# A change to a kernel

A Trainium2 kernel in raw Bass. Each change is traced through the code before it is run; then its result is given, and at the end why.

## The inputs

From the reference program:

~~~python
D_MODEL = 1024
BATCH = 1
SEQ = 1024
DEPTH = 1
HEAD = 64
RMS_EPS = 1e-6
A_WIDTH = D_MODEL
A_HEADS = A_WIDTH // HEAD
DECAY_LORA = 64
ICL_LORA = 64
GATE_LORA = 128
VRES_LORA = 32
A_COLS = 3 * A_WIDTH + DECAY_LORA + ICL_LORA + GATE_LORA
A_SPLITS = (A_WIDTH, 2 * A_WIDTH, 3 * A_WIDTH, 3 * A_WIDTH + DECAY_LORA, 3 * A_WIDTH + DECAY_LORA + ICL_LORA)
GN_EPS = 64e-5
DILATION_GROUPS = ((128, 1), (512, 4), (2048, 16))
B_HEADS_PER_GROUP = 4
B_HEADS = B_HEADS_PER_GROUP * len(DILATION_GROUPS)
B_WIDTH = B_HEADS * HEAD
B_OUT = B_HEADS_PER_GROUP * HEAD
B_COLS = 3 * B_WIDTH
DIL_BLOCK = 128
ROPE_THETA = 10000.0
C_WIDTH = D_MODEL
C_GROUPS = 8
C_CHUNK = 128
C_COLS = 2 * C_WIDTH
LN_EPS = 1e-5
N_BRANCHES = 3
GATE_COLS = N_BRANCHES * D_MODEL
IN_COLS = A_COLS + B_COLS + C_COLS + GATE_COLS
IN_SPLITS = (A_COLS, A_COLS + B_COLS, A_COLS + B_COLS + C_COLS)
N_GROUPS = 4
EXPERTS_PER_GROUP = 8
N_EXPERTS = N_GROUPS * EXPERTS_PER_GROUP
TOP_K = 2
~~~

The reference program's inputs, by name, type and shape:

~~~text
x: float32 [1, 1024, 1024]
norm_mix: float32 [1, 1024]
w_in: float32 [1, 1024, 10752]
mu_a: float32 [1, 3328]
w_decay0: float32 [1, 1024]
w_decay2: float32 [1, 64, 1024]
a0: float32 [1, 1024]
a2: float32 [1, 64, 1024]
g2: float32 [1, 128, 1024]
k_k: float32 [1, 1024]
k_a: float32 [1, 1024]
r_k: float32 [1, 16, 64]
lnx_w: float32 [1, 1024]
lnx_b: float32 [1, 1024]
vres_mu: float32 [0, 32]
vres_w1: float32 [0, 1024, 32]
vres_w2: float32 [0, 32, 1024]
vres_b: float32 [0, 1024]
sgu_ln_w: float32 [1, 1024]
sgu_ln_b: float32 [1, 1024]
sgu_ws: float32 [1, 8, 128, 128]
sgu_bs: float32 [1, 8, 128]
gate_b: float32 [1, 3, 1024]
w_pa: float32 [1, 1024, 1024]
w_pb: float32 [1, 256, 1024]
w_pc: float32 [1, 1024, 1024]
w_out: float32 [1, 1024, 1024]
norm_ffn: float32 [1, 1024]
router_grp: float32 [1, 1024, 4]
router_grp_b: float32 [1, 4]
router_exp: float32 [1, 1024, 32]
router_exp_b: float32 [1, 32]
moe_w1: float32 [1, 32, 1024, 512]
moe_w3: float32 [1, 32, 1024, 512]
moe_w2: float32 [1, 32, 512, 1024]
norm_final: float32 [1024]
~~~

## The kernel

This version passes the check below. Parts that the changes do not touch are left out, as marked.

~~~python
from contextlib import ExitStack
import concourse.bass as bass
from concourse import mybir
import numpy as np
F32 = mybir.dt.float32
I32 = mybir.dt.int32
U32 = mybir.dt.uint32
U8 = mybir.dt.uint8
ALU = mybir.AluOpType
ACT = mybir.ActivationFunctionType
AX = mybir.AxisListType
ds = bass.ds
# ... lines 13 to 20 left out
PAIRS = A_WIDTH // P
CH = 64
# ... lines 23 to 30 left out
LEAD_UNITS = 2
LAST_WINDOW = LEAD_UNITS + 2 * (PAIRS - 1)
WIDE_UNITS = (*range(LEAD_UNITS), LAST_WINDOW, SIDE_UNITS - 1)
# ... lines 34 to 148 left out
    def after(self, name, i=0):
# ... lines 150 to 260 left out
def phase_rwkv(nc, x, table_rows, w_in, w_decay2, a2, g2, cd, hT, table, ident, ya_d, z_channel, z_token, blocks_g, blocks_t, blocks_n, w0, spare_w, w0_in):
    marks = []
    with ExitStack() as ctx:
        k = Kit(nc, "rwkv", ctx, marks)
        J = NCH // 2
        NG = 2
        GJ = J // NG
        M = 2 * J
        GM = M // NG
# ... lines 270 to 282 left out
        kx, v, icl, pw, pinv, kk, sq, Y, y_out = (
            k.sb(n, [P, T]) for n in ("k", "v", "icl", "pw", "pinv", "kk", "sq", "Y", "y_out"))
        sig, Bh, Kh, cs = pinv, kk, sq, pw
# ... lines 286 to 288 left out
        G = k.sb("G", [P, M, 2, CH])
        Tt = k.sb("Tt", [P, M, CH])
        Nt = k.sb("Nt", [P, M, CH])
        Xf = k.sb("Xf", [P, GM, CH])
        ET = k.sb("ET", [P, 2, GJ, CH])
        RH = k.sb("RH", [P, 2, GJ, CH])
        LY = k.sb("LY", [P, 2, 2, GJ, CH])
        Sf = k.sb("Sf", [P, 2, CH])
# ... lines 297 to 307 left out
        scr = LY[:, :, :, :, :].rearrange("p c y j n -> p (c y j n)")
        pp = k.ps("pp", [P, 8, HALF])
# ... lines 310 to 320 left out
        side_copied = k.sem("side_copied")
        side_dve = k.sem("side_dve")
# ... lines 323 to 336 left out
        PM = sems("pe", "w a v kk rk g var gram turn Z0 X4 T4 N4 X5 N5 UT ER LY S Y")
        PA = sems("act", "k r v sig icl sq P Pinv root yroot yq TT Z0 U LY")
        PV = sems("dve", "kadd kk cs ka kf radd rk2 vadd kmax rp kn kt pl Kh rt at b bt Bh bonus G UP step nb "
                         "Xf T4 N4 N5 diag E RH S0 Sf Y vm vc Yv Yp Yn Yl Yb Yg")
# ... lines 341 to 350 left out
        def units(b):
            return pp[:, b, :].rearrange("p (m n) -> p m n", n=CH)
        def half(ap, h):
            return ap[:, h * HALF:(h + 1) * HALF]
# ... lines 355 to 367 left out
            return SIDE_WIDE if u in WIDE_UNITS else SIDE_NARROW
        def side_product(u, name):
            return SIDE_STEPS * u + side_order(u).index(name)
        def side_bank(u, name):
            if u in WIDE_UNITS:
                return {"M2": 2, "M3": 2, "M5": 4}.get(name, 7)
            return 2 if name == "M3" else 7
        def copied(u, name):
            return 4 * u + ("x", "e1", "e2", "C21").index(name) + 1
        def dve_steps(u):
            return ("S1", "S3", "S2", "S4", "C11", "F", "C22", "C12")
        def summed(u, name):
            return sum(len(dve_steps(i)) for i in range(u)) + dve_steps(u).index(name) + 1
        PAIR_ORDER = ("M2", "M1", "M6", "M7", "M4", "M5", "M3")
# ... lines 382 to 387 stand in the diff
            return 4 * p + ("x", "e1", "e2", "C21").index(name) + 1
        def pair_added(p, name):
            return 3 * p + ("C11", "C22", "C12").index(name) + 1
        def pair_corner(tile, lower):
            return wt[1 - tile][:, HK * lower:HK * lower + HK, :]
        def pair_sum(i):
            return (Tt, Tt, Nt)[i][:, M // 2 * (i % 2):M // 2 * (i % 2) + M // 2, :].rearrange("p m n -> p (m n)").rearrange("p (k n) -> p k n", k=HK)
        def stage_product(p):
            return SIDE_STEPS * (LEAD_UNITS + 2 * p) if p + 1 < PAIRS else SIDE_STEPS * (LAST_WINDOW + 1)
        def stage_unit(p, g):
            return stage_product(p) // SIDE_STEPS + g
        def raw_of(u):
            return flat[:, 0:KT * 2 * P].rearrange("p (k n) -> p k n", k=KT) if u == 1 else side_raw[:, :, :]
        def corner(u, tile, lower):
# ... lines 402 to 447 left out
        spare = G[:, :, :, :].rearrange("p m a n -> p (m a n)")
# ... lines 449 to 452 left out
        def _(sp):
# ... lines 454 to 462 left out
            for p in range(PAIRS):
# ... lines 464 to 474 left out
                sp.wait_ge(PV["G"], 4 * p + 4)
                for b in range(2 * BLOCKS):
                    rows, cols = b * GRID, b % BLOCKS * GRID
                    sp.dma_start(blocks_g[b * M:(b + 1) * M, :, :].rearrange("m s t -> s m t"),
                                 G[rows:rows + GRID, :, 0, cols:cols + GRID]).then_inc(diag_out, 16)
# ... lines 480 to 491 left out
                for src, dst in ((blocks_t, Tt), (blocks_n, Nt)):
# ... lines 493 to 503 left out
                for g in range(NG):
                    next_side(stage_unit(p, g) + 1)
# ... lines 506 to 513 left out
        def _(pe):
# ... lines 515 to 519 left out
            def across(bank, lhsT, rhs, h):
                return pe.matmul(pp[:, bank, :], lhsT, half(rhs, h), start=True, stop=True)
            for j in range(2):
                lora_down(pe, j, 1, range(KT))
            pe.wait_ge(const_in, 6 * 16)
            B11, B21, B22 = hT[:, 0:HK, 0:HALF], hT[:, HK:KT, 0:HALF], hT[:, HK:KT, HALF:T]
            def factors(u, name):
                s1, s2, s3, s4 = sums_of(u)
                return {"M1": (corner(u, 0, 0), B11), "M2": (corner(u, 0, 1), B21), "M3": (s4, B22), "M4": (corner(u, 1, 1), T4),
                        "M5": (s1, T1), "M6": (s2, T2), "M7": (s3, T3)}[name]
            def ready(u, name):
                wide = u in WIDE_UNITS
                if name == side_order(u)[0]:
                    raw_landed(pe, u)
# ... lines 534 to 540 stand in the diff
                    if u == 0:
                        pe.wait_ge(PA["icl"], 2)
                    if u == 1:
                        pe.wait_ge(side_dve, summed(0, "C12"))
                    if u == LAST_WINDOW:
                        pe.wait_ge(PV["UP"], 8 * PAIRS)
                        pe.wait_ge(PV["G"], 4 * PAIRS)
                if name == "M6":
                    pe.wait_ge(side_dve, summed(u, "S4" if wide else "C11"))
                    if wide:
                        pe.wait_ge(side_copied, copied(u, "x"))
                    if u == 0:
                        pe.wait_ge(tsums, 4)
                if name == "M5" and wide and u == 1:
                    pe.wait_ge(side_dve, summed(0, "C22"))
                if name == "M5" and not wide:
                    pe.wait_ge(side_copied, copied(u, "C21"))
                if name == "M7":
                    pe.wait_ge(side_copied, copied(u, "e1"))
                if name == "M4":
                    pe.wait_ge(side_copied, copied(u, "e2"))
                if name == "M3":
                    pe.wait_ge(side_dve, summed(u, "C11"))
# ... lines 564 to 584 left out
            def side(n):
                for _ in range(n):
                    next(sides)
            def gap(p, g, i):
                if i or g or p + 1 == PAIRS:
                    side(4)
            def paired(p, name):
# ... lines 592 to 616 left out
                if name == "M3":
                    pe.wait_ge(pair_dve, pair_added(p, "C22"))
                fresh = name in ("M2", "M1", "M5")
                for c in range(HK):
                    mm = pe.matmul(pp[:, PAIR_BANK[name], :], left[:, c, :], right[:, c, :], start=fresh and c == 0, stop=c == HK - 1,
                                   skip_group_check=True)
                mm.then_inc(pair_mm, 1)
            def lora_wa(p):
                pe.wait_ge(lw_in[0], 16 * p + 16)
                pe.wait_ge(lw_in[1], 16 * p + 16)
                for h in range(2):
                    for j, bank, name in ((0, h, "w"), (1, RATE_BANK[h], "a")):
                        rows = slice(j * CH, (j + 1) * CH)
                        pe.matmul(pp[:, bank, :], lw[rows, j, :], half(lo[rows, 0, :], h), start=True, stop=True).then_inc(PM[name], 1)
            def head_sums(banks, crossed):
                for r, c, h in ((0, 0, 0), (1, 1, 0), (0, 1, 1), (1, 0, 1)):
                    rows = slice(r * CH, (r + 1) * CH)
                    mm = pe.matmul(pp[c * CH:(c + 1) * CH, banks[h], :], one_bd[rows, rows], half(crossed[rows], h), start=True, stop=True)
# ... lines 635 to 644 stand in the diff
                    pe.wait_ge(pair_copied, pair_copy(p, "C21"))
                else:
                    pe.wait_ge(pair_dve, pair_added(p, "C12"))
                project(V_BANK[h], wt[2], h).then_inc(PM["v"], 1)
            def sum_rk(p):
                pe.wait_ge(PV["rk2"], 3 * p + 3)
                pe.wait_ge(PA["v"], 4 * p + 4)
                head_sums(V_BANK, rn).then_inc(PM["rk"], 1)
            def lora_g(p, banks=(5, 6)):
                pe.wait_ge(lw_in[2], 16 * p + 16)
                if p + 2 < PAIRS:
                    pe.wait_ge(PV["bonus"], 2 * p + 6)
                elif p + 1 < PAIRS:
                    pe.wait_ge(PV["Yg"], 2 * p)
                for h in range(2):
                    across(banks[h], lw[:, 2, :], lo[:, 1, :], h).then_inc(PM["g"], 1)
            def sum_var(p, banks=(0, 1)):
                pe.wait_ge(PA["yq"], 3 * p + 3)
                if p + 2 < PAIRS:
                    pe.wait_ge(PA["sig"], 2 * (p + 2) + 2)
                if p + 1 == PAIRS:
                    pe.wait_ge(PV["Yg"], 2 * p)
                head_sums(banks, y_out).then_inc(PM["var"], 1)
            def grams(p, jj):
# ... lines 669 to 671 left out
                if 4 * p + jj >= 2:
                    pe.wait_ge(PV["UP"], 2 * (4 * p + jj - 1))
                    pe.wait_ge(PV["G"], 4 * p + jj - 1)
                if jj == 0 and p:
                    pe.wait_ge(PV["Y"], 2 * p)
                if jj == 1:
                    pe.wait_ge(side_dve, summed(LEAD_UNITS + 2 * p - 1, "C12"))
                for j in (2 * jj, 2 * jj + 1):
                    for b, x in enumerate((icl, kx)):
                        for h, c2 in ((0, 0), (1, 1), (0, 1), (1, 0)):
                            rows, tok = slice(h * CH, (h + 1) * CH), slice((2 * j + c2) * CH, (2 * j + c2 + 1) * CH)
                            col = (j % 2) * 256 + b * P
                            out = pp[c2 * CH:(c2 + 1) * CH, 2 * (jj % 2) + h, col:col + P]
                            mm = pe.matmul(out.rearrange("p (a t) -> p a t", a=2), x[rows, tok], RA[rows, lo_i:lo_i + 2, tok],
                                           start=True, stop=True)
                mm.then_inc(PM["gram"], 1)
            def turn(p, j):
                if j == 0:
                    pe.wait_ge(PV["Kh"], p + 1)
                    pe.wait_ge(PV["Bh"], p + 1)
                    pe.wait_ge(PV["vadd"], p + 1)
                    if p:
# ... lines 694 to 701 stand in the diff
                    pe.wait_ge(PA["TT"], 8 * p + j - 1)
                for a, x in enumerate((at, Kh, v, Bh)):
                    mm = pe.transpose(pp[:, turn_bank(j), a * P:(a + 1) * P], x[:, j * P:(j + 1) * P], ident[:, :])
                mm.then_inc(PM["turn"], 1)
            def by_half(bank, m, lhsT, rhs, n=CH):
                for c2 in range(2):
                    rows = slice(c2 * CH, (c2 + 1) * CH)
                    mm = pe.matmul(bank[rows, m, 0:n], lhsT[rows], rhs[rows], start=True, stop=True)
                return mm
            def z0(p, g):
                pe.wait_ge(PV["G"], 4 * p + 4)
                pe.wait_ge(PV["vc"], p + 1)
                if g:
                    pe.wait_ge(PA["Z0"], 2 * p + 1)
                else:
                    pe.wait_ge(PV["UP"], 8 * p + 8)
                for m in range(GM):
                    mm = by_half(units(3), m, G[:, g * GM + m, 1, :], TT[:, g * GM + m, 3, :])
                mm.then_inc(PM["Z0"], 1)
            def chunks(p, g):
                n = 2 * p + g
                ms = range(g * GM, (g + 1) * GM)
                if g == 0:
# ... lines 725 to 739 stand in the diff
                pe.wait_ge(PV["Xf"], 2 * n + 1)
                if n:
                    pe.wait_ge(PV["Y"], n)
                    pe.wait_ge(PA["LY"], n)
                for m in ms:
                    mm = by_half(units(1), m % GM, Nt[:, m, :], Xf[:, m % GM, :])
# ... lines 746 to 751 stand in the diff
                gap(p, g, 1)
                pe.wait_ge(PV["T4"], n + 1)
                for m in ms:
                    mm = by_half(units(0), m % GM, G[:, m, 0, :], Tt[:, m, :])
                mm.then_inc(PM["X5"], 1)
                if g == 0 and p:
                    lora_g(p - 1)
                gap(p, g, 2)
                pe.wait_ge(PV["Xf"], 2 * n + 2)
                pe.wait_ge(PV["N4"], n + 1)
                for m in ms:
                    mm = by_half(units(2), m % GM, Xf[:, m % GM, :], Nt[:, m, :])
                mm.then_inc(PM["N5"], 1)
                gap(p, g, 3)
                pe.wait_ge(PV["N5"], n + 1)
                pe.wait_ge(PA["Z0"], 2 * p + 2)
                if n:
                    pe.wait_ge(PV["Sf"], 8 * n)
                for m in ms:
                    wide = pp[:, 3 + m % GM // 4, :].rearrange("p (m n) -> p m n", n=P)
                    mm = by_half(wide, m % 4, Nt[:, m, :], TT[:, m, 0:2, :].rearrange("p a n -> p (a n)"), P)
# ... lines 773 to 775 left out
                for j in range(g * GJ, (g + 1) * GJ):
                    for h, c2 in ((0, 0), (1, 1), (0, 1), (1, 0)):
                        m, rows = mindex(j, h), slice(c2 * CH, (c2 + 1) * CH)
                        col = (j % GJ) * P
                        mm = pe.matmul(pp[h * CH:(h + 1) * CH, c2, col:col + P].rearrange("p (a t) -> p a t", a=2),
                                       TT[rows, m, 1, :], TT[rows, m, 4:6, :], start=True, stop=True)
                mm.then_inc(PM["ER"], 1)
                for y in range(2):
                    for j in range(g * GJ, (g + 1) * GJ):
                        for step in range(2):
                            for h, c2 in ((0, 0), (1, 1), (0, 1), (1, 0)):
                                m, rows = mindex(j, h), slice(c2 * CH, (c2 + 1) * CH)
                                col = y * GJ * CH + (j % GJ) * CH
                                out = pp[h * CH:(h + 1) * CH, 2 + c2, col:col + CH]
                                if y == 0:
                                    pair = ((4, 0), (2, 3))[step]
                                else:
                                    pair = ((0, 5), (3, 6))[step]
                                mm = pe.matmul(out, TT[rows, m, pair[0], :], TT[rows, m, pair[1], :],
                                               start=step == 0, stop=step == 1)
                mm.then_inc(PM["LY"], 1)
                gap(p, g, 5)
                pe.wait_ge(PV["RH"], n + 1)
                pe.wait_ge(PA["LY"], n + 1)
                if g == 0:
                    pe.wait_ge(PV["S0"], p + 1)
                for i in range(2 * GJ):
                    c = 8 * g + i
                    j, c2 = i // 2, i % 2
                    if i or g:
# ... lines 806 to 812 stand in the diff
                        mm = pe.matmul(pp[rows, 1, c2 * 256 + j * CH:c2 * 256 + (j + 1) * CH], Sf[rows, c % 2, :], RH[rows, c2, j, :],
# ... lines 814 to 820 stand in the diff
            pe.wait_ge(lora_dve, 5)
            lora_wa(0)
            paired(0, "M7")
            for name in ("M4", "M5"):
                paired(0, name)
            side(4)
            paired(0, "M3")
            project_v(0, 0)
            sum_kk(0)
            project_v(0, 1)
            side(12)
            sum_rk(0)
            side(4 * SIDE_STEPS * LEAD_UNITS - 16)
            for p in range(PAIRS):
# ... lines 835 to 838 left out
                if p + 1 == PAIRS:
                    pe.wait_ge(PA["TT"], 8 * p + 8)
                    side(14)
                if p + 1 < PAIRS:
                    paired(p + 1, "M2")
                    paired(p + 1, "M1")
                    z0(p, 0)
                    paired(p + 1, "M6")
                    lora_wa(p + 1)
                    paired(p + 1, "M7")
                    if p:
                        sum_var(p - 1)
                    paired(p + 1, "M4")
                    paired(p + 1, "M5")
                    z0(p, 1)
                    paired(p + 1, "M3")
# ... lines 855 to 861 stand in the diff
                    side(14)
                    z0(p, 1)
                for g in range(NG):
                    chunks(p, g)
            pe.wait_ge(PV["Y"], 2 * PAIRS)
            lora_g(PAIRS - 1, (0, 3))
            side(4)
            sum_var(PAIRS - 1, (5, 6))
            side(4 * SIDE_STEPS - 4)
        @block.scalar
        def _(act):
            def pair_copy_to(p, name):
                product, dst = {"x": ("M2", half(kx, 0)), "e1": ("M6", half(kx, 1)), "e2": ("M7", half(r_of(p), 1)),
                                "C21": ("M4", half(r_of(p), 0))}[name]
# ... lines 876 to 882 left out
            for h in range(2):
                for j in range(2):
                    act.wait_ge(lora_mm, 2 * h + j + 1)
                    act.activation(half(lo[:, j, :], h), pp[:, LORA_BANK[h][j], :], ACT.Copy, scale=lom[:, j:j + 1]).then_inc(lora_act, 1)
# ... lines 887 to 891 left out
            def shifted_k(p):
                if p >= 2:
                    act.wait_ge(PV["Y"], 2 * p - 2)
                act.wait_ge(pair_dve, pair_added(p, "C12"))
                act.activation(scr[:, 1:T], kx[:, 0:T - 1], ACT.Copy, scale=column(MU_K, p)).then_inc(PA["k"], 1)
            def shifted_r(p):
                act.wait_ge(PV["kadd"], 2 * p + 2)
                act.wait_ge(pair_dve, pair_added(p, "C22"))
                act.wait_ge(pair_copied, pair_copy(p, "C21"))
                act.activation(scr[:, 1:T], r_of(p)[:, 0:T - 1], ACT.Copy, scale=column(MU_R, p)).then_inc(PA["r"], 1)
            def shifted_v(p, h):
                act.wait_ge(PV["radd"], 2 * p + 2)
                act.wait_ge(PM["v"], 2 * p + h + 1)
                act.activation(half(v, h), pp[:, V_BANK[h], :], ACT.Copy, scale=rest(MU_V, p)).then_inc(PA["v"], 1)
                n = HALF - h
                act.activation(scr[:, h * HALF + 1:h * HALF + 1 + n], pp[:, V_BANK[h], 0:n], ACT.Copy,
                               scale=column(MU_V, p)).then_inc(PA["v"], 1)
            def decay_gate(p):
# ... lines 910 to 912 left out
                for h in range(2):
                    act.wait_ge(PM["w"], 2 * p + h + 1)
                    act.activation(half(sig, h), pp[:, h, :], ACT.Sigmoid, bias=column(W0, p)).then_inc(PA["sig"], 1)
            def rate_gate(p):
                if p:
                    act.wait_ge(PM["gram"], 4 * p)
                for h in range(2):
                    act.wait_ge(PM["a"], 2 * p + h + 1)
                    act.activation(half(icl, h), pp[:, RATE_BANK[h], :], ACT.Sigmoid, bias=column(A0, p)).then_inc(PA["icl"], 1)
            def crossed_square(dst, src, scale, done):
                rows = slice(0, P)
                act.activation(half(dst, 0), half(src, 0), ACT.Square, scale=scale[rows] if scale is not None else 1.0).then_inc(done, 1)
                for r in range(2):
                    rows, other = slice(r * CH, (r + 1) * CH), slice((1 - r) * CH, (2 - r) * CH)
                    act.activation(half(dst[other], 1), half(src[rows], 1), ACT.Square,
                                   scale=scale[rows] if scale is not None else 1.0).then_inc(done, 1)
            def squares(p):
# ... lines 930 to 932 left out
                crossed_square(sq, kx, column(K_K, p), PA["sq"])
# ... lines 934 to 938 left out
            def root(p):
                act.wait_ge(PV["kmax"], 2 * p + 2)
                act.activation(sq[:, :], sq[:, :], ACT.Sqrt).then_inc(PA["root"], 1)
            def yroot(p):
                act.wait_ge(PV["Yv"], p + 1)
# ... lines 944 to 949 left out
            def side_copy(u, name, dst, stored):
# ... lines 951 to 953 left out
                act.activation(side_z[dst][:, :], pp[:, side_bank(u, name), :], ACT.Copy).then_inc(side_copied, 1)
# ... lines 955 to 963 left out
            def store_c11(u):
                act.wait_ge(side_dve, summed(u, "C11"))
                side_store(u, "x", 0, 0)
            def store_c12(u):
                act.wait_ge(side_dve, summed(u, "C12"))
                side_store(u, "e1", 0, 1)
            def store_c22(u):
                act.wait_ge(side_dve, summed(u, "C22"))
                side_store(u, "e2", 1, 1)
            def copy_c21(u):
                side_copy(u, "M4", "x", 2 * u + 1)
                act.wait_ge(side_copied, copied(u, "C21"))
# ... lines 976 to 991 left out
            def side_narrow(u, i):
                if i == 0:
                    side_copy(u, "M2", "x", 2 * u)
                    if u - 1 not in WIDE_UNITS:
                        store_c12(u - 1)
                if i == 2:
                    side_copy(u, "M6", "e1", u)
                    store_c11(u)
                if i == 3:
                    side_copy(u, "M7", "e2", u)
                if i == 4:
                    copy_c21(u)
                if i == 6:
                    store_c22(u)
# ... lines 1006 to 1009 left out
            def z0(p, g):
                act.wait_ge(PM["Z0"], 2 * p + g + 1)
                act.activation(TT[:, g * GM:(g + 1) * GM, 0, :], units(3), ACT.Copy).then_inc(PA["Z0"], 1)
            def chunks(p, g):
                n = 2 * p + g
                u = stage_unit(p, g)
                if g or p + 1 == PAIRS:
                    side_narrow(u, 0)
                for i in range(1, 4):
                    side_narrow(u, i)
                act.wait_ge(PM["UT"], n + 1)
                act.activation(TT[:, g * GM:(g + 1) * GM, 0:2, :].rearrange("p m a n -> p m (a n)"),
                               bank2(3).rearrange("p (m n) -> p m n", n=P), ACT.Copy).then_inc(PA["U"], 1)
                side_narrow(u, 4)
                act.wait_ge(PM["LY"], n + 1)
                if n:
                    act.wait_ge(PV["Y"], n)
                if g == 0 and p + 1 < PAIRS:
                    act.wait_ge(PV["vadd"], p + 2)
# ... lines 1029 to 1034 stand in the diff
            rate_gate(0)
            pair_copy_to(0, "C21")
            side_wide(0, "M1")
            shifted_k(0)
            squares(0)
            shifted_r(0)
            shifted_v(0, 0)
            root(0)
            shifted_v(0, 1)
            decays(0)
            for u in range(LEAD_UNITS):
                for name in SIDE_WIDE[u == 0:]:
                    side_wide(u, name)
            for p in range(PAIRS):
# ... lines 1049 to 1055 left out
                if p + 1 < PAIRS:
                    pair_copy_to(p + 1, "x")
                    z0(p, 0)
                    pair_copy_to(p + 1, "e1")
                    decay_gate(p + 1)
                    pair_copy_to(p + 1, "e2")
                    rate_gate(p + 1)
                    pair_copy_to(p + 1, "C21")
                    if p:
                        yroot(p - 1)
                    z0(p, 1)
                    act.wait_ge(PV["vadd"], p + 1)
                    shifted_k(p + 1)
                    squares(p + 1)
                    shifted_r(p + 1)
# ... lines 1071 to 1080 stand in the diff
                        side_wide(LAST_WINDOW, name)
                    yroot(p - 1)
                    for name in SIDE_WIDE[5:]:
                        side_wide(LAST_WINDOW, name)
                    z0(p, 1)
                for g in range(NG):
                    chunks(p, g)
            ysquare(PAIRS - 1)
            side_wide(SIDE_UNITS - 1, "M1")
            yroot(PAIRS - 1)
            for name in SIDE_WIDE[1:]:
                side_wide(SIDE_UNITS - 1, name)
        @block.gpsimd
        def _(pool):
# ... lines 1095 to 1108 left out
            for p in range(PAIRS):
# ... lines 1110 to 1116 left out
                for x in (Tt, Nt):
                    pool.memset(x[:, :, :], 0.0).then_inc(blank, 1)
        @block.vector
        def _(dve):
# ... lines 1121 to 1134 left out
            def pair_add(p, name):
                product, copy, dst = {"C11": ("M1", "x", half(kx, 0)), "C22": ("M5", "e2", half(r_of(p), 1)),
                                      "C12": ("M3", "e1", half(kx, 1))}[name]
# ... lines 1138 to 1147 left out
            def side_step(ins, u, name):
                done[0] += 1
                assert summed(u, name) == done[0], (u, name)
                ins.then_inc(side_dve, 1)
            def side_sums(u, names=("S1", "S3", "S2", "S4")):
# ... lines 1153 to 1157 left out
                for name in names:
                    if name == "S1":
                        side_step(dve.tensor_tensor(s1, corner(u, 1, 0), corner(u, 1, 1), ALU.add), u, "S1")
                        dve.wait_ge(side_dve, summed(u, "S1"))
                    if name == "S3":
                        side_step(dve.tensor_tensor(s3, corner(u, 0, 0), corner(u, 1, 0), ALU.subtract), u, "S3")
                    if name == "S2":
                        side_step(dve.tensor_tensor(s2, s1, corner(u, 0, 0), ALU.subtract), u, "S2")
                        dve.wait_ge(side_dve, summed(u, "S2"))
                    if name == "S4":
                        side_step(dve.tensor_tensor(s4, corner(u, 0, 1), s2, ALU.subtract), u, "S4")
            def side_add(u, name):
                dst, product, after = {"C11": ("x", "M1" if u not in WIDE_UNITS else "M2", "x"), "F": ("e1", "M5", "e1"),
                                       "C22": ("e2", "M5", "e2"), "C12": ("e1", "M3", "e1")}[name]
                dve.wait_ge(side_mm, side_product(u, product) + 1)
                dve.wait_ge(side_copied, copied(u, after))
                if name == "C12":
                    dve.wait_ge(side_dve, summed(u, "F"))
# ... lines 1176 to 1180 left out
            def decay_sums(p):
                dve.wait_ge(PA["sig"], 2 * p + 2)
# ... lines 1183 to 1187 left out
                dve.tensor_tensor_scan(cs[:, :], running[:, :], sig[:, :], 0.0, ALU.mult, ALU.add).then_inc(PV["cs"], 1)
            def rates(p):
                dve.wait_ge(PA["icl"], 2 * p + 2)
# ... lines 1191 to 1193 left out
                dve.tensor_scalar(rn[:, :], icl[:, :], column(K_A, p), rest(K_A, p), ALU.mult, ALU.add).then_inc(PV["ka"], 1)
            def mix_shift(name, mark, dst, col, p):
                dve.wait_ge(PA[name], p + 1)
                dve.tensor_scalar(dst[:, 0:1], dst[:, 0:1], rest(col, p), None, ALU.mult).then_inc(PV[mark], 1)
                dve.scalar_tensor_tensor(out=dst[:, 1:T], in0=dst[:, 1:T], scalar=rest(col, p), in1=scr[:, 1:T],
                                         op0=ALU.mult, op1=ALU.add).then_inc(PV[mark], 1)
            def keys(p):
                mix_shift("k", "kadd", kx, MU_K, p)
                dve.wait_ge(PV["kadd"], 2 * p + 2)
                if p:
                    dve.wait_ge(PM["turn"], 8 * p)
                dve.tensor_scalar(kk[:, :], kx[:, :], column(K_K, p), None, ALU.mult).then_inc(PV["kk"], 1)
                dve.wait_ge(PV["ka"], p + 1)
                dve.wait_ge(PA["sq"], 3 * p + 3)
                dve.tensor_tensor(kx[:, :], kx[:, :], rn[:, :], ALU.mult).then_inc(PV["kf"], 1)
            def receive(p):
                mix_shift("r", "radd", r_of(p), MU_R, p)
# ... lines 1211 to 1217 stand in the diff
                for rows, to, h in ((slice(0, P), slice(0, P), 0), (slice(0, CH), slice(CH, P), 1), (slice(CH, P), slice(0, CH), 1)):
                    dve.scalar_tensor_tensor(out=half(rn[to], h), in0=half(r_of(p)[rows], h), scalar=column(R_K, p)[rows],
                                             in1=half(kx[rows], h), op0=ALU.mult, op1=ALU.mult).then_inc(PV["rk2"], 1)
            def inverse_norms(p):
                dve.wait_ge(PA["root"], p + 1)
                dve.reciprocal(sq[:, :], sq[:, :]).then_inc(PV["rp"], 1)
            def scaled(p):
                dve.wait_ge(PV["vadd"], p + 1)
                dve.wait_ge(PM["rk"], p + 1)
                for h in range(2):
                    if p >= 2:
                        dve.wait_ge(PV["Yb"], p - 1)
                    dve.tensor_tensor(half(bonus[p % 2], h), pp[:, V_BANK[h], :], half(v, h), ALU.mult).then_inc(PV["bonus"], 1)
                yield
                last = chunked(pw[:, :])[:, :, CH - 1:CH].to_broadcast([P, NCH, CH])
                dve.wait_ge(PV["rp"], p + 1)
                dve.tensor_tensor(kk[:, :], kk[:, :], sq[:, :], ALU.mult).then_inc(PV["kn"], 1)
# ... lines 1235 to 1246 left out
                dve.scalar_tensor_tensor(out=chunked(at)[:, :, 1:CH], in0=chunked(kk[:, :])[:, :, 1:CH], scalar=-1.0,
                                         in1=chunked(pw[:, :])[:, :, 0:CH - 1], op0=ALU.mult,
                                         op1=ALU.mult).then_inc(PV["at"], 1)
                dve.tensor_scalar(chunked(at)[:, :, 0:1], chunked(kk[:, :])[:, :, 0:1], -1.0, None,
                                  ALU.mult).then_inc(PV["at"], 1)
                yield
                dve.tensor_tensor(icl[:, :], kk[:, :], icl[:, :], ALU.mult).then_inc(PV["b"], 1)
                yield
                dve.wait_ge(PV["b"], p + 1)
                dve.tensor_tensor(icl[:, :], icl[:, :], pinv[:, :], ALU.mult).then_inc(PV["bt"], 1)
# ... lines 1257 to 1259 left out
                dve.tensor_tensor(chunked(Bh[:, :]), chunked(icl[:, :]), last, ALU.mult).then_inc(PV["Bh"], 1)
            def masks(p, jj):
                n = 4 * p + jj
                dve.wait_ge(PM["gram"], n + 1)
                if jj == 0 and p:
# ... lines 1265 to 1267 left out
                    dve.wait_ge(PM["LY"], 2 * p)
# ... lines 1269 to 1272 left out
                ms = slice(4 * jj, 4 * jj + 4)
                strict8 = strict.unsqueeze(1).unsqueeze(1).to_broadcast([P, 4, 2, CH])
                upto8 = upto.unsqueeze(1).to_broadcast([P, 4, CH])
                dve.tensor_tensor(G[:, ms, :, :], both[:, 1 - r_i, :, :, :], strict8, ALU.mult).then_inc(PV["G"], 1)
                for b in range(2):
                    dve.tensor_tensor(TT[:, ms, 5 + b, :], both[:, r_i, :, b, :], upto8, ALU.mult).then_inc(PV["UP"], 1)
# ... lines 1279 to 1303 left out
            def variance(p):
                dve.wait_ge(PM["var"], p + 1)
                dve.tensor_scalar(y_out[:, :], bank2(0 if p + 1 < PAIRS else 5), 1.0 / HEAD, GN_EPS, ALU.mult, ALU.add).then_inc(PV["Yv"], 1)
# ... lines 1307 to 1314 left out
            def gated(p):
# ... lines 1316 to 1319 left out
                for h in range(2):
                    dve.wait_ge(PM["g"], 2 * p + h + 1)
                    dve.tensor_tensor(half(y_out, h), half(Y, h), pp[:, 5 + h if p + 1 < PAIRS else 3 * h, :], ALU.mult).then_inc(PV["Yg"], 1)
# ... lines 1323 to 1339 left out
            def chunks(p, g, other):
                n = 2 * p + g
                u = stage_unit(p, g)
                ms = slice(g * GM, (g + 1) * GM)
# ... lines 1344 to 1346 left out
                dve.wait_ge(PM["X4"], n + 1)
                if n:
                    dve.wait_ge(PM["N5"], n)
                dve.tensor_tensor(Xf[:, :, :], units(0), over(lfold[:, 0, :], GM), ALU.mult).then_inc(PV["Xf"], 1)
# ... lines 1351 to 1354 left out
                dve.tensor_tensor(Tt[:, ms, :], Tt[:, ms, :], units(1), ALU.add).then_inc(PV["T4"], 1)
                dve.wait_ge(PM["N4"], n + 1)
                dve.tensor_tensor(Nt[:, ms, :], Nt[:, ms, :], units(2), ALU.add).then_inc(PV["N4"], 1)
# ... lines 1358 to 1360 left out
                dve.tensor_tensor(Xf[:, :, :], units(0), over(lfold[:, 1, :], GM), ALU.mult).then_inc(PV["Xf"], 1)
# ... lines 1362 to 1364 left out
                dve.tensor_tensor(Nt[:, ms, :], Nt[:, ms, :], units(2), ALU.add).then_inc(PV["N5"], 1)
# ... lines 1366 to 1368 left out
                ends = plast[p % 2][:, 8 * g:8 * g + 8].rearrange("p (j c) -> p c j", c=2).unsqueeze(3).to_broadcast([P, 2, GJ, CH])
                dve.wait_ge(PV["pl"], p + 1)
                dve.tensor_tensor(ET[:, :, :, :], fold.unsqueeze(1).unsqueeze(1).to_broadcast([P, 2, GJ, CH]), ends,
                                  ALU.mult).then_inc(PV["diag"], 1)
                between(1 + g)
                dve.wait_ge(PM["ER"], n + 1)
                dve.wait_ge(PV["diag"], n + 1)
                both = pp[:, 0:2, :].rearrange("p c (j a n) -> p c j a n", j=GJ, a=2)
                dve.tensor_tensor(ET[:, :, :, :], ET[:, :, :, :], both[:, :, :, 0, :], ALU.add).then_inc(PV["E"], 1)
                toks = r_of(p)[:, g * HALF:(g + 1) * HALF].rearrange("p (j c t) -> p c j t", j=GJ, c=2)
                dve.tensor_tensor(RH[:, :, :, :], both[:, :, :, 1, :], toks, ALU.add).then_inc(PV["RH"], 1)
                if g == 0:
                    dve.memset(Sf[:, 0, :], 0.0).then_inc(PV["S0"], 1)
                dve.wait_ge(PA["LY"], n + 1)
                for i in range(2 * GJ):
# ... lines 1384 to 1390 stand in the diff
                dve.wait_ge(PM["Y"], n + 1)
                if g == 0 and p:
                    dve.wait_ge(PV["Yb"], p)
                    dve.wait_ge(PV["Yg"], 2 * p)
                out = Y[:, g * HALF:(g + 1) * HALF].rearrange("p (j c t) -> p c j t", j=GJ, c=2)
                dve.tensor_tensor(out, pp[:, 1, :].rearrange("p (c j t) -> p c j t", c=2, j=GJ), LY[:, :, 1, :, :],
                                  ALU.add).then_inc(PV["Y"], 1)
                side_add(u, "C12")
            side_sums(0)
            decay_sums(0)
            rates(0)
            pair_add(0, "C22")
            pair_add(0, "C12")
            keys(0)
# ... lines 1405 to 1415 left out
            side_add(0, "C22")
            next(steps)
            side_add(0, "C12")
# ... lines 1419 to 1421 left out
            for name in ("C11", "F", "C22", "C12"):
                side_add(1, name)
            for p in range(PAIRS):
# ... lines 1425 to 1429 left out
                side_sums(LEAD_UNITS + 2 * p)
                if p + 1 < PAIRS:
# ... lines 1432 to 1437 left out
                    pair_add(p + 1, "C22")
                    pair_add(p + 1, "C12")
# ... lines 1440 to 1445 left out
                else:
# ... lines 1447 to 1451 left out
                    side_add(LAST_WINDOW, "C22")
                    side_add(LAST_WINDOW, "C12")
# ... lines 1454 to 1466 left out
            side_add(SIDE_UNITS - 1, "C22")
            side_add(SIDE_UNITS - 1, "C12")
# ... lines 1469 to 1471 left out
QKV_LAST_READ = {"M1": "M1", "M2": "C11", "M5": "C22", "M6": "E1", "M3": "C12", "M7": "E2", "M4": "C21"}
QKV_BANKS = 6
def phase_qkv(nc, w_in, w_pc, w0, w0_in, z_u, z_v, ws, bs, ln_w, ln_b, cd, hT, ident, QK, VS, yC, y_extra, rows):
    with ExitStack() as ctx:
# ... lines 1476 to 1490 left out
        pp = k.ps("pp", [P, 8, HALF])
# ... lines 1492 to 1542 left out
        def _(dve):
# ... lines 1544 to 1614 left out
            for q in range(UNITS_QK):
# ... lines 1616 to 1632 left out
                op(dve.tensor_tensor(QK[:, b, columns(1)], QK[:, b, columns(0)], bank(q, "M5"), ALU.add), f"C22{q}")
                after(f"F{q}")
                op(dve.tensor_tensor(QK[:, a, columns(1)], QK[:, a, columns(1)], bank(q, "M3"), ALU.add), f"C12{q}")
                after(f"C22{q}")
# ... lines 1637 to 1648 left out
        def _(sp):
# ... lines 1650 to 1670 left out
            for q in range(UNITS_QK):
                sp.wait_ge(sums, marks[f"C12{q}"])
# ... lines 1673 to 1677 left out
                elif q + 2 == UNITS_QK:
# ... lines 1679 to 1818 left out
def phase_attend(nc, cd, scratch, z_gate, w_pc, ya_d, QK, VS, ident, table, yA, yB, yC, mT, w_pa, w_pb, wp0, wp0_in, w0_in):
    with ExitStack() as ctx:
# ... lines 1821 to 1838 left out
        pp = k.ps("pp", [P, 8, HALF])
# ... lines 1840 to 1848 left out
        S = k.sem("scores")
        PT = k.sem("turned")
        PV = k.sem("weighted")
# ... lines 1852 to 1921 left out
        def _(pe):
            def quarters():
                for n in range(2 * KT):
                    kt, h = n // 2, n % 2
                    for quarter in range(4):
                        if quarter == 0:
                            if h == 0 and kt:
                                pe.wait_ge(wp_in[kt % 2], 16 * ((kt + 1) // 2))
                            elif h == 0:
# ... lines 1931 to 1943 left out
            for r in range(ROUNDS):
                for u, n, group, j, windows, blk in pair(r):
# ... lines 1946 to 1948 left out
                    for pr in range(2):
                        for wi, kk in enumerate(keys(group, j, pr, windows, blk)):
                            for hf in range(2):
                                rows = slice(hf * HEAD, (hf + 1) * HEAD)
                                mm = pe.matmul(score_tile(u, 2 * pr + hf, wi), q[u][rows, pr, :],
                                               kk[rows].rearrange("p a r l -> p (a r l)"), start=True, stop=True)
# ... lines 1955 to 2087 left out
LAST_READ = {"M1": "C11", "M5": "C22", "M2": "C11", "M6": "E1", "M3": "C12", "M7": "E2", "PB0": "multPB0", "PB1": "multPB1", "M4": "C21",
             "PB2": "multPB2", "PB3": "multPB3"}
def phase_merge(nc, z_gates, w_pa, w_pb, yA, yB, table, mT, w_out, wo, wo_in, wp0, wp0_in, spare):
    with ExitStack() as ctx:
# ... lines 2092 to 2100 left out
        pp = k.ps("pp", [P, 8, HALF])
# ... lines 2102 to 2120 left out
        def _(dve):
# ... lines 2122 to 2167 left out
            for q in range(Q):
# ... lines 2169 to 2188 left out
                op(dve.tensor_tensor(m1[u], e3[u], bank(q, "M5"), ALU.add), f"C22{q}")
                after(f"F{q}")
                op(dve.tensor_tensor(e1[u], e1[u], bank(q, "M3"), ALU.add), f"C12{q}")
                after(f"C22{q}")
                gated(m1[u], b, 1, 0, f"C22{q}")
                after(f"C12{q}")
                gated(e1[u], a, 1, 0, f"C12{q}")
# ... lines 2196 to 2285 left out
def phase_out(nc, x, wr_g, wr_e, rb_g, rb_e, norm_ffn, cd, mT, wo, wo_in, free, ident, x2_d, h2_d, nf,
              slot_u, wts, unit_i, extra_i, tok_u, moe):
    with ExitStack() as ctx:
# ... lines 2289 to 2328 left out
        pp = k.ps("pp", [P, 8, HALF])
# ... lines 2330 to 2354 left out
        def wide(ap, shape):
            return ap.to_broadcast(shape)
        @block.vector
        def _(dve):
# ... lines 2359 to 2365 left out
            def choose(t):
# ... lines 2367 to 2373 left out
                link(dve.tensor_tensor(em[:, t, :].rearrange("p (g e) -> p g e", g=4),
                                       LG[:, t, 8:40].rearrange("p (g e) -> p g e", g=4),
                                       wide(goh[:, t, :].unsqueeze(2), [P, 4, 8]), ALU.add))
# ... lines 2377 to 2428 left out
            link(dve.tensor_tensor(cnt[:, :, :], wide(exc[:, :].unsqueeze(2), [P, E, 8]),
                                   wide(cst["thresholds"][:, :].unsqueeze(1), [P, E, 8]), ALU.is_gt))
# ... lines 2431 to 2438 left out
            link(dve.tensor_tensor(ov[:, :, :], pos, wide(cap[:, :].unsqueeze(1), [P, NT, E]), ALU.is_ge))
            link(dve.tensor_tensor(ov[:, :, :], ov[:, :, :], wide(over[:, 3:4, :], [P, NT, E]), ALU.mult))
            link(dve.tensor_tensor(sl[:, :, :], pos, wide(base[:, :].unsqueeze(1), [P, NT, E]), ALU.add))
            link(dve.tensor_tensor(sl[:, :, :], sl[:, :, :], ov[:, :, :], ALU.add))
            link(dve.scalar_tensor_tensor(out=ov[:, :, :], in0=pos, scalar=float(SLOTS), in1=wide(shift[:, :].unsqueeze(1), [P, NT, E]),
# ... lines 2444 to 2451 left out
            link(dve.tensor_tensor(flat_ramp, wide(slots.unsqueeze(2), shape), wide(cst["block_start"][:, :].unsqueeze(1), shape), ALU.is_ge), "ramp")
# ... lines 2453 to 2458 left out
            link(dve.tensor_tensor(ex[:, :, 0:4], LG[:, :, 0:4], wide(g8[:, :, 0:1], [P, NT, 4]), ALU.subtract))
# ... lines 2460 to 2599 left out
def phase_experts(nc, moe, w_d, h2_d, y_d, x2_d, x2, nf, ident, tok_u, unit_i, extra_i, slot_u, wts, norm_final, out, spare):
    with ExitStack() as ctx:
# ... lines 2602 to 2610 left out
        pp = k.ps("pp", [P, 8, HALF])
# ... lines 2612 to 2616 left out
        silu_s, copied = (k.sem(n) for n in ("silu_s", "copied"))
# ... lines 2618 to 2624 left out
        M = k.steps("more_pe", ["turn", "w1", "w3", "w2"])
# ... lines 2626 to 2628 left out
        nf_in, spread, summed, added, squares, mean, roots, rstd, scaled, stored = (
            k.sem(f"last_{n}") for n in ("nf_in", "spread", "summed", "added", "squares", "mean", "roots", "rstd", "scaled", "stored"))
# ... lines 2631 to 2716 left out
        def _(pe):
# ... lines 2718 to 2741 left out
            def lower(n):
                landed(pe, "w2", n)
                pe.wait_ge(hidT_s, n + 1)
                if n:
                    pe.wait_ge(copied, n)
# ... lines 2747 to 2775 left out
            pe.wait_ge(copied, N)
# ... lines 2777 to 2804 left out
            for i, t in enumerate(PE_TILES):
# ... lines 2806 to 2810 left out
                mm.then_inc(summed, 1)
        @block.scalar
        def _(act):
            for n in range(N + 1):
# ... lines 2815 to 2819 left out
                if n:
# ... lines 2821 to 2824 left out
                    act.activation(yo[u][:, :], bank2(6), ACT.Copy).then_inc(copied, 1)
                    act.wait_ge(copied, m + 1)
# ... lines 2827 to 2841 left out
            for t in range(NT):
                if t in PE_TILES:
                    act.wait_ge(summed, PE_TILES.index(t) + 1)
# ... lines 2845 to 3006 left out
~~~

## The check

Each version is built for the chip and then run in the instruction-level simulator with its race detector on. The run must end, and the outputs must be finite and agree with the reference within bounds. A version can fail by a data race, a semaphore race, a deadlock, NaN or inf, wrong values, a read of memory that it has not written, or a refusal by the build. The simulator fills memory that was never written with NaN and refuses most reads of bytes that still belong to an earlier tile.

## Change 1, to the kernel above

~~~diff
--- before.py
+++ after.py
@@ -382,6 +382,10 @@
         PAIR_BANK = {"M2": 5, "M5": 5, "M3": 5, "M1": 6, "M6": 6, "M7": 6, "M4": 6}
         V_BANK = (6, 5)
         RATE_BANK = (2, 4)
+        def key_bank(p):
+            return RATE_BANK if p else (0, 1)
+        def early(p, g):
+            return g == 1 and p + 2 < PAIRS
         def pair_product(p, name):
             return len(PAIR_ORDER) * p + PAIR_ORDER.index(name) + 1
         def pair_copy(p, name):
@@ -534,7 +538,7 @@
                     if u and u - 1 in WIDE_UNITS:
                         pe.wait_ge(side_copied, copied(u - 1, "C21"))
                     elif u:
-                        pe.wait_ge(side_dve, summed(u - 1, "C12"))
+                        pe.wait_ge(side_dve, summed(u - 1, "C22"))
                 if name == "M1" and not wide:
                     pe.wait_ge(side_copied, copied(u, "x"))
                 if name == "M2" and wide:
@@ -635,10 +639,8 @@
                 return mm
             def sum_kk(p):
                 pe.wait_ge(PA["sq"], 3 * p + 3)
-                pe.wait_ge(PA["sig"], 2 * p + 2)
-                if p >= 2:
-                    pe.wait_ge(PV["Yv"], p - 1)
-                head_sums((0, 1), sq).then_inc(PM["kk"], 1)
+                pe.wait_ge(PA["icl" if p else "sig"], 2 * p + 2)
+                head_sums(key_bank(p), sq).then_inc(PM["kk"], 1)
             def project_v(p, h):
                 pe.wait_ge(wt_in[2], 16 * p + 16)
                 if h == 0:
@@ -694,8 +696,10 @@
                         pe.wait_ge(PV["Sf"], NCH * p)
                 if p + j == 0:
                     pe.wait_ge(side_dve, summed(LEAD_UNITS - 1, "C22"))
-                if j == 1 and p:
-                    pe.wait_ge(side_dve, summed(LEAD_UNITS + 2 * p - 1, "C12"))
+                if j == 1 and p and early(p - 1, 1):
+                    pe.wait_ge(side_copied, copied(LEAD_UNITS + 2 * p, "x"))
+                elif j == 1 and p:
+                    pe.wait_ge(side_dve, summed(LEAD_UNITS + 2 * p - 1, "C22"))
                 elif j == 1:
                     pe.wait_ge(side_copied, copied(LEAD_UNITS - 1, "C21"))
                 if j >= 2:
@@ -725,15 +729,12 @@
                     pe.wait_ge(inv_in, 16 * 4 * BLOCKS * (p + 1))
                     pe.wait_ge(PV["UP"], 8 * p + 8)
                     if p + 1 < PAIRS:
-                        pe.wait_ge(PV["kmax"], 2 * p + 4)
-                        pe.wait_ge(PA["icl"], 2 * p + 4)
-                    else:
+                        pe.wait_ge(PA["sig"], 2 * p + 4)
+                    if p:
                         pe.wait_ge(PV["Yv"], p)
-                else:
-                    pe.wait_ge(PV["Sf"], 8 * n)
-                for m in ms:
-                    mm = by_half(units(0), m % GM, G[:, m, 0, :], Tt[:, m, :])
-                mm.then_inc(PM["X4"], 1)
+                    for m in ms:
+                        mm = by_half(units(0), m % GM, G[:, m, 0, :], Tt[:, m, :])
+                    mm.then_inc(PM["X4"], 1)
                 if g == 0 and p + 1 < PAIRS:
                     sum_rk(p + 1)
                 gap(p, g, 0)
@@ -746,6 +747,8 @@
                 mm.then_inc(PM["T4"], 1)
                 if p + 1 == PAIRS and g == 0:
                     pe.wait_ge(side_dve, summed(LAST_WINDOW, "C12"))
+                if p + 1 < PAIRS and g == 0:
+                    pe.wait_ge(PV["kmax"], 2 * p + 4)
                 for m in ms:
                     mm = by_half(units(2), m % GM, Xf[:, m % GM, :], Nt[:, m, :])
                 mm.then_inc(PM["N4"], 1)
@@ -806,7 +809,7 @@
                         pe.wait_ge(PV["Sf"], NCH * p + c)
                     for h in range(2):
                         rows = slice(h * CH, (h + 1) * CH)
-                        mm = pe.matmul(pp[rows, 4 if c2 == 0 else 0, 0:CH], ET[rows, c2, j, :], Sf[rows, c % 2, :], start=True, stop=True)
+                        mm = pe.matmul(pp[rows, 4, c2 * CH:(c2 + 1) * CH], ET[rows, c2, j, :], Sf[rows, c % 2, :], start=True, stop=True)
                     mm.then_inc(PM["S"], 1)
                     for h in range(2):
                         rows = slice(h * CH, (h + 1) * CH)
@@ -814,7 +817,12 @@
                                        start=True, stop=True)
                     if i + 1 == 2 * GJ:
                         mm.then_inc(PM["Y"], 1)
-                    side((i + 1) // 2 - i // 2)
+                    if g == 0 and i % 2 == 0:
+                        for m in (GM + i, GM + i + 1):
+                            mm = by_half(units(0), m % GM, G[:, m, 0, :], Tt[:, m, :])
+                        if i + 2 == 2 * GJ:
+                            mm.then_inc(PM["X4"], 1)
+                    side(1 if early(p, g) or i % 2 else 0)
             for name in ("M2", "M1", "M6"):
                 paired(0, name)
             pe.wait_ge(lora_act, 6)
@@ -855,7 +863,8 @@
                     project_v(p + 1, 0)
                     sum_kk(p + 1)
                     project_v(p + 1, 1)
-                    side(4)
+                    if p == 0:
+                        side(4)
                 else:
                     z0(p, 0)
                     sum_var(p - 1)
@@ -1029,6 +1038,8 @@
                 act.activation(LY[:, :, :, :, :].rearrange("p c y j n -> p (c y j n)"), bank2(2), ACT.Copy).then_inc(PA["LY"], 1)
                 side_narrow(u, 5)
                 side_narrow(u, 6)
+                if early(p, g):
+                    side_narrow(u + 1, 0)
             pair_copy_to(0, "e1")
             decay_gate(0)
             pair_copy_to(0, "e2")
@@ -1071,10 +1082,11 @@
                     act.wait_ge(PM["turn"], 8 * p + 8)
                     act.wait_ge(PV["bonus"], 2 * p + 2)
                     shifted_v(p + 1, 0)
+                    shifted_v(p + 1, 1)
                     root(p + 1)
-                    shifted_v(p + 1, 1)
                     decays(p + 1)
-                    side_narrow(stage_unit(p, 0), 0)
+                    if p == 0:
+                        side_narrow(stage_unit(p, 0), 0)
                 else:
                     z0(p, 0)
                     for name in SIDE_WIDE[3:5]:
@@ -1211,7 +1223,7 @@
             def norms(p):
                 dve.wait_ge(PM["kk"], p + 1)
                 for h in range(2):
-                    dve.tensor_scalar(half(sq, h), pp[:, h, :], 1e-24, None, ALU.max).then_inc(PV["kmax"], 1)
+                    dve.tensor_scalar(half(sq, h), pp[:, key_bank(p)[h], :], 1e-24, None, ALU.max).then_inc(PV["kmax"], 1)
             def bonus_weights(p):
                 dve.wait_ge(PV["radd"], 2 * p + 2)
                 dve.wait_ge(PV["kf"], p + 1)
@@ -1384,7 +1396,7 @@
                     c = 8 * g + i
                     j, c2 = i // 2, i % 2
                     dve.wait_ge(PM["S"], NCH * p + c + 1)
-                    dve.tensor_tensor(Sf[:, (c + 1) % 2, :], pp[:, 4 if c2 == 0 else 0, 0:CH], LY[:, c2, 0, j, :],
+                    dve.tensor_tensor(Sf[:, (c + 1) % 2, :], pp[:, 4, c2 * CH:(c2 + 1) * CH], LY[:, c2, 0, j, :],
                                       ALU.add).then_inc(PV["Sf"], 1)
                     if i in (1, 3):
                         side_add(u, "F" if i == 1 else "C22")
~~~

### Trace

1. The hunks, in order.
- `key_bank`, `early` are new: banks (2, 4) for p >= 1, and g == 1 with p <= 5.
- First product of a narrow-preceded side unit: waits C22 instead of C12 of unit u-1.
- `sum_kk`: banks 0,1 become 2,4; the `Yv` wait goes, and `icl` replaces `sig`.
- `turn`, j == 1: waits `copied(...,"x")` or C22 instead of C12.
- `chunks` on PE: X4 of g == 1 leaves its old place; waits on `sig` and `Yv` change; the `Sf` wait goes.
- N4 gains a `kmax` wait.
- State product: bank 4 only, columns `c2 * CH`.
- State loop: X4 of g == 1 goes into bank 0; `side` runs 8 times when early.
- `side(4)` and ACT `side_narrow(...,0)` stay only for p == 0; ACT takes the early one at the end of `chunks`.
- ACT: `shifted_v(p+1,1)` goes before `root`.
- DVE: `norms` and `Sf` read the new banks.

2. Sizes: with T = 1024 and CH = 64, NCH = 16, J = 8, GJ = 4, M = 16, GM = 8, PAIRS = 8. `LAST_WINDOW` is 16. `stage_unit(p,0)` is 2+2p for p <= 6 and 17 for p = 7, so the stages end at unit 18 and the last unit is 19, which is wide.

3. State product. Does S(c+1) overwrite what DVE still reads in bank 4? `pe.wait_ge(PV["Sf"], NCH * p + c)` before S(c) requires adds 0..c-1 complete, and the only bank-4 reader in the loop is that add. For c = 1 the wait is 1, for c = 7 it is 7, and for g = 1, i = 0 it is 8. Writer and reader never overlap, and no accumulation group stays open.

4. X4 in the loop: i = 0, 2, 4, 6 gives m = 8,9 up to 14,15, all eight. `PM["X4"]` rises at i = 6, giving 2p+2 for DVE's `n + 1` with n = 2p+1. Does ER data still sit in bank 0? E and RH read it, and PE waited `PV["RH"]` n+1 before the loop; VectorE is FIFO. Tt rows 8..15 are loaded (`inv_in` was waited for all blocks) and G is covered by `UP` 8p+8. The next bank-0 write, X5, waits `T4`, later on DVE than the Xf read.

5. Removed `Sf` wait in g == 1: can N4 overwrite M3 of the g == 0 unit in bank 2? T4 waits `Xf` 2n+1, and DVE issues that Xf after `side_add(u, "C12")`, so that read is over. Closed for N4.

6. `sum_kk` in banks 2,4. The rate gate read them; `icl` 2(p+1)+2 is waited. DVE `norms` reads them; the next writes are N4 in bank 2 and UT in banks 3,4, both behind `kmax` 2p+4. X4 in bank 0 and T4 in bank 1 need `sig` 2p+4 and the variance read `Yv` p, both now waited. `sum_rk` uses 5,6. Since `kmax` was formerly waited before X4, a later wait adds no cycle.

7. Side counts. A unit has 7 products of 4 yields, 28. Gaps 0..5 give 24 and a loop gives 4; an early loop gives 8, its last 4 being M2 of the next unit. For p = 0 the kept `side(4)` starts unit 2; for p = 1..6 the early loop of p-1 did it; p = 7 has its own path. ACT matches: p = 0, then early for p-1 = 0..5. The totals balance.

8. Early M2, bank 7, at i = 4..7: it waits `summed(u,"C22")`, which DVE issues at i = 3 after add 3. PE at i = 4 has already issued S(4), and DVE does not need that M2, so no cycle shows. `next_side` waits are left out. The turn at j == 1 waits for the x copy, so bank 7 is drained. M1 comes after `z0(p,1)`, which waits on ACT's Z0.

9. `shifted_v(p+1,1)` ahead of `root`: `project_v(p+1,1)` follows `sum_kk`, which needs `sq` and `icl`, both earlier on ACT. No cycle.

10. What else did C12 in the first hunk protect? For narrow units M3 is in bank 2: `return 2 if name == "M3" else 7`. C12 reads that bank. A wide unit writes bank 2 with M2: `{"M2": 2, "M3": 2, "M5": 4}`. Wide units after narrow ones are 16 and 19.

11. Unit 16: unit 15's C12 is waited by `grams(7, 1)`, `summed(LEAD_UNITS + 2 * p - 1, "C12")`, unit 15. Ordered.

12. Unit 19: M1 comes first (bank 7) and now waits only C22 of unit 18. M2's branch has cases for u == 0, u == 1 and `LAST_WINDOW`; none for 19. The u == 1 case waits `summed(0, "C12")`, exactly the bank-2 read, needed since unit 1's first product waits only on C21. For unit 19 the old first-product wait on C12(18) did that work.

13. Does something else order M2(19) after C12(18)? DVE issues C12(18) directly after the `PV["Y"]` increment that reaches 16, while PE waits only for `PV["Y"]` 16. PE then runs `lora_g` (waits `lw_in`), M1, and `sum_var`, which waits `PA["yq"]` and `Yg` 14. ACT's `ysquare(7)` stands before `side_wide(SIDE_UNITS - 1, "M1")`, so the next unit's ACT work does not pull C12 in first; its own waits are left out. M6 waits S4 of unit 19, which would cover C12, but M2 ahead of M6 is what the explicit u == 1 wait indicates: after M6 that wait would be redundant. `SIDE_WIDE` itself is left out.

14. The Trainium skill's PSUM page says a TensorE write and a VectorE read of one bank and quadrant at once collide, and the hardware does not arbitrate. With `Y` as the last known common point, M2(19) on bank 2 is unordered with the C12(18) read.

15. Weighing: the state loop, the key banks and the early M2 close on printed waits. The dropped C12 wait leaves the final wide unit's M2 against the last narrow C12, an ordering gap a race detector would report whatever the usual timing. The unprinted order and waits leave some doubt. The forecast is a data race on PSUM bank 2.

Verdict before the run: it fails with a data race (chance of passing: 30 in 100).

### Result

The version failed with a data race.

~~~text
PsumBankConflict: PSUM bank conflict (core 0): PE WRITE(rwkv_pp) and the earlier DVE READ(rwkv_pp) both use PSUM bank 2, partitions 0-31, and nothing orders them: the earlier instruction is DVE instruction #1125 and engine PE is only synchronized with DVE instructions through #1124.
Prior Instruction I-11175 : DVE TensorTensor wait:S[rwkv_side_dve]>=150 out=[dt.float32@rwkv_side_ze1_set:[[512, 128], [1, 512]]] in=[dt.float32@rwkv_side_ze1_set:[[512, 128], [1, 512]], dt.float32@rwkv_pp_set+1024:[[4096, 128], [1, 512]]] op=AluOpType.add  update:S[rwkv_side_dve]++1
Current Instruction I-7521 :  PE Matmult out=[dt.float32@rwkv_pp_set+1024:[[4096, 128], [1, 512]]] in=[dt.float32@mix_hT_set+4096:[[8192, 128], [1, 512]], dt.float32@rwkv_side_raw_set+1024:[[2048, 128], [1, 128]]] start_tensor_calc=True stop_tensor_calc=False tile_size=(128, 128) tile_position=(0, 0) 
~~~

## Trying a fix

Steps 12 and 13 found this fault. The DVE instruction #1125 waits `side_dve` >= 150 = 8 * 18 + 6, so it is C12 of unit 18; the PE write to bank 2 is M2 of unit 19, ordered only through #1124. M2 needs its own C12 wait, as unit 1 has.

~~~diff
--- before.py
+++ after.py
@@ -545,6 +545,6 @@
                     if u == 0:
                         pe.wait_ge(PA["icl"], 2)
-                    if u == 1:
-                        pe.wait_ge(side_dve, summed(0, "C12"))
+                    if u in (1, SIDE_UNITS - 1):
+                        pe.wait_ge(side_dve, summed(u - 1, "C12"))
                     if u == LAST_WINDOW:
                         pe.wait_ge(PV["UP"], 8 * PAIRS)
~~~

M2 of unit 19 now waits for `side_dve` 152, the increment of the C12 that reads bank 2; unit 1 keeps its wait. No cycle appears: M3 of unit 18 is issued in the last state loop, and C12 needs nothing from unit 19. Unit 16 is covered by `grams(7, 1)` and the mask waits. The message came at the end of the phase, so little of this phase remains in which a second fault could hide, though later left-out waits leave some doubt. Chance of passing: 88 in 100.

The patched version passed the check.

The pass confirms that a C12 wait on M2 of the last wide unit closes the race; the patched version was not run on a chip. It cures the fault. The wait also holds what PE issues after M2, but the kernel before the change waited for the same C12 even earlier, ahead of the first product of unit 19, so most of the change is kept. The first-product wait could be mended instead, with C12 for wide units, but that would also hold M1, which writes bank 7. The value of `SIDE_UNITS` rests on a left-out line.

## Why change 1 failed

The Trainium skill's PSUM page decides the case: accesses by two engines to one bank and quadrant must be ordered, because the hardware does not arbitrate. Before the change, unit 19's first product waited for C12 of unit 18, and that wait covered the later M2 as well. An overlap on a chip would raise a collision error and can give wrong data, and an early M2 would overwrite M3. How often the two would overlap on a chip is not shown.

The trace in hindsight. Steps 12 and 13 decided it: the old first-product wait was unit 19's only printed protection for bank 2.

Step 7 is partly false: "Gaps 0..5 give 24". `gap` calls `side(4)` only `if i or g or p + 1 == PAIRS`, so a g == 0 stage below the last pair gets 20. The kept `side(4)` or the early loop supplies the missing 4, so the total of 28 still balances.

Step 13 rested on the unprinted `SIDE_WIDE` order and `ysquare` waits, and step 2's last unit 19 on the unprinted `SIDE_UNITS`. The failing run settles that nothing orders M2 after C12 and that the last wide unit follows unit 18.

To carry over. When a shared wait is weakened to an earlier step of the previous unit, list every bank and buffer that the steps no longer waited for read or write. Then check, for each kind of next unit, here wide after narrow, that some other wait or queue order still covers its first conflicting access to each of them.
